# A change to a kernel

A Trainium2 kernel in raw Bass. Each change is traced through the code before it is run; then its result is given, and at the end why.

## The inputs

From the reference program:

~~~python
D_MODEL = 1024
BATCH = 1
SEQ = 1024
DEPTH = 1
DEC_BATCH = 8
DEC_SEQ = 8
PAST_LEN = 2048
PAGE_SIZE = 128
N_HEADS = 8
NOPE_DIM = 64
ROPE_DIM = 32
V_HEAD = 64
Q_LORA = 384
KV_LORA = 256
ATTN_WIDTH = N_HEADS * V_HEAD
CONV_CH = 512
CONV_K = 31
IN_WIDTH = Q_LORA + KV_LORA + ROPE_DIM + 2 * CONV_CH
MIX_WIDTH = ATTN_WIDTH + CONV_CH
D_FF = ((8 * D_MODEL // 3 + 255) // 256) * 256
PLE_DIM = 256
ROPE_THETA = 10000.0
Q_BLOCK = 128
EPS = 1e-6
NEG_INF = -1e30
SCALE = 1.0 / math.sqrt(NOPE_DIM + ROPE_DIM)
kernel_name = "hymba_conformer_mla_decoder_step"
F32 = jnp.float32
_drawn_inputs = setup_inputs
def setup_inputs(seed: int = 0) -> dict:
    key = jax.random.key(seed)
    ks = iter(jax.random.split(key, 48))
    def nrm(shape, scale=1.0):
        return jax.random.normal(next(ks), shape, F32) * scale
    def gain(n):
        return 1.0 + nrm((DEPTH, n), 0.05)
    n_pages = PAST_LEN // PAGE_SIZE
    n_used = DEC_BATCH * n_pages
    n_pool = n_used + n_used // 4
    page_table = jax.random.permutation(next(ks), n_pool)[:n_used].reshape(DEC_BATCH, n_pages).astype(jnp.int32)
    return {
        "x_prompt": nrm((BATCH, SEQ, D_MODEL)),
        "x_sample": nrm((DEC_BATCH, DEC_SEQ, D_MODEL)),
        "cache_ckv": nrm((DEPTH, n_pool, PAGE_SIZE, KV_LORA)),
        "cache_kpe": nrm((DEPTH, n_pool, PAGE_SIZE, ROPE_DIM)),
        "state_conv": nrm((DEPTH, DEC_BATCH, CONV_K - 1, CONV_CH), 0.5),
        "page_table": page_table,
        "p_prompt": nrm((DEPTH, BATCH, SEQ, PLE_DIM)),
        "p_sample": nrm((DEPTH, DEC_BATCH, DEC_SEQ, PLE_DIM)),
        "norm_mix": gain(D_MODEL),
        "w_in": nrm((DEPTH, D_MODEL, IN_WIDTH), D_MODEL ** -0.5),
        "q_lora_norm": gain(Q_LORA),
        "w_uq": nrm((DEPTH, Q_LORA, N_HEADS * (NOPE_DIM + ROPE_DIM)), Q_LORA ** -0.5),
        "kv_norm": gain(KV_LORA),
        "w_uk": nrm((DEPTH, KV_LORA, N_HEADS * NOPE_DIM), KV_LORA ** -0.5),
        "w_uv": nrm((DEPTH, KV_LORA, N_HEADS * V_HEAD), KV_LORA ** -0.5),
        "q_nope_norm": gain(NOPE_DIM),
        "k_nope_norm": gain(NOPE_DIM),
        "q_pe_norm": gain(ROPE_DIM),
        "k_pe_norm": gain(ROPE_DIM),
        "conv_w": nrm((DEPTH, CONV_K, CONV_CH), CONV_K ** -0.5),
        "conv_b": nrm((DEPTH, CONV_CH), 0.02),
        "conv_ln_g": gain(CONV_CH),
        "conv_ln_b": nrm((DEPTH, CONV_CH), 0.02),
        "norm_out_attn": gain(ATTN_WIDTH),
        "norm_out_conv": gain(CONV_CH),
        "w_out": nrm((DEPTH, MIX_WIDTH, D_MODEL), MIX_WIDTH ** -0.5),
        "norm_ffn": gain(D_MODEL),
        "w_gate": nrm((DEPTH, D_MODEL, D_FF), D_MODEL ** -0.5),
        "w_up": nrm((DEPTH, D_MODEL, D_FF), D_MODEL ** -0.5),
        "w_down": nrm((DEPTH, D_FF, D_MODEL), D_FF ** -0.5),
        "norm_ple": gain(D_MODEL),
        "w_ple_gate": nrm((DEPTH, D_MODEL, D_MODEL), D_MODEL ** -0.5),
        "w_ple_proj": nrm((DEPTH, PLE_DIM, D_MODEL), PLE_DIM ** -0.5),
    }
def setup_inputs(seed=0):
    import zlib
    import numpy as np
    out = dict(_drawn_inputs(seed))
    spreads = {}
    factors = {'q_pe_norm': 6.385,
     'conv_ln_b': 5.203,
     'norm_ple': 8.0,
     'q_nope_norm': 4.556,
     'k_nope_norm': 3.422}
    for name, (base, spread) in spreads.items():
        noise = np.random.default_rng([zlib.crc32(name.encode()), seed]).standard_normal(out[name].shape)
        drawn = base * np.exp(spread * noise) if base else spread * noise
        out[name] = __import__('jax').numpy.asarray(drawn.astype(out[name].dtype))
    for name, factor in factors.items():
        out[name] = (out[name] * factor).astype(out[name].dtype)
    return out
~~~

## The kernel

This version passes the check below. Parts that the changes do not touch are left out, as marked.

~~~python
from contextlib import ExitStack, contextmanager
import numpy as np
import concourse.bass as bass
from concourse import mybir
P = 128
DM = 1024
SEQ = 1024
NSEQ, TQ = 8, 8
NS = NSEQ * TQ
PAST, PAGE = 2048, 128
NPAGE = PAST // PAGE
NH, DN, DR, DV = 8, 64, 32, 64
DQ = DN + DR
QL, KL = 384, 256
CC, CK = 512, 31
HIST = CK - 1
# ... lines 17 to 22 left out
TILES = SEQ // P
NT = TILES + 1
NTOK = SEQ + NS
KC = DM // P
LC = KL // P
CCH = CC // P
# ... lines 29 to 38 left out
DN_BANKS = {p: ((6, 7, 2, 5), (3, 4, 1, 0))[i % 2] for i, p in enumerate(DN_PRODUCTS)}
# ... lines 40 to 43 left out
DN_EVAC = {tile: i + 1 for i, tile in enumerate(DN_TILES)}
DN_DONE = {tile: i + 1 for i, tile in enumerate(tile for tile in DN_TILES if tile[1] != 3)}
DN_RING, DN_LEAD = 6, 3
STEPS = TILES * NH // 2
SPLITS = [(0, -1), (0, 1), (1, -1), (1, 1), (0, 0), (1, 0)]
# ... lines 49 to 55 stand in the diff
HT = 64
NHT = NTOK // HT
PAIRS = DFF // P
TH = NTOK // 2
# ... lines 60 to 86 left out
UNITS = [(0, 0), (1, 0), (0, 1), (1, 1), (0, 2), (1, 2), (2, 0), (2, 1), (2, 2), (3, 0), (3, 1), (3, 2)]
NU = len(UNITS)
# ... lines 89 to 104 left out
COLS = {}
for _n, _k in (("norm_out_attn", 4), ("norm_out_conv", 4), ("norm_ffn", 8),
               ("norm_ple", 8), ("conv_b", 4)):
    COLS[_n] = (sum(k for _, k in COLS.values()), _k)
NCOL = sum(k for _, k in COLS.values())
class Chain:
    def __init__(self, eng, sem):
        self.eng, self.sem, self.base, self.n = eng, sem, 0, 0
    def link(self, ins):
        self.n += 1
        ins.then_inc(self.sem, 1)
        self.eng.wait_ge(self.sem, self.base + self.n)
    @contextmanager
    def loop(self, count, per):
        before = self.n
# ... lines 120 to 124 left out
def build(nc, A, O):
    ctx = ExitStack()
    with ctx:
# ... lines 128 to 132 left out
        ident = sb("ident", [P, P])
        mhalf = sb("mhalf", [P, 4 * NH])
        gcol = sb("gcol", [P, NCOL])
        unit_out = sb("unit_out", [1, 3])
# ... lines 137 to 156 left out
        eps_n = sb("eps_n", [P, 3 * NH])
# ... lines 158 to 167 left out
        tapw = sb("tapw", [P, CCH, CK])
# ... lines 169 to 177 left out
        glu_s = sb("glu_s", [P, CCH, NSEQ, HIST + TQ])
# ... lines 179 to 193 left out
        class Region:
# ... lines 195 to 200 left out
            def take_split(self, name, *shape):
                at = self.at
                self.take(*shape)
                part = window(name, at, shape, F32R)
                return part.bitcast(F32), part
# ... lines 206 to 232 left out
        prod = R.take(YQ, TQ, CK)
# ... lines 234 to 239 left out
        tap_rows = R.take(CC)[0:CK, :]
        gain_rows = R.take(P)[0:NCOL, :]
        R = Region(y0_at)
        y0 = R.take(SEQ)
        y_s = R.take(CCH, NSEQ, TQ)
        glu_start = R.at
        glu = R.take(CCH, HIST + SEQ)
# ... lines 247 to 266 left out
        glu_new = R.take(CCH, NS)
# ... lines 268 to 307 left out
        ms_k = R.take(NPAGE, NH)
        rstd_k = R.take(NPAGE, NH)
# ... lines 310 to 328 left out
        qT_lo_r = [Region(h * SEQ).take_split(f"qT_lo{h}", SEQ)[1] for h in range(NH)]
        kT_lo_r = [Region(lo_at + h * SEQ).take_split(f"kT_lo{h}", SEQ)[1] for h in range(NH)]
# ... lines 331 to 333 left out
        prob = [R.take(SEQ), glu_s[:, :, :, :].rearrange("p a b c -> p (a b c)")[:, 0:SEQ]]
        spare = [TILES * NH * P, R.at, s_self_end + 2 * SEQ, kpe_end]
        assert TILES * NH * P + 512 <= lo_at and R.at + 512 <= y0_at - 2 * P and 2 * PT0 <= 2 * SEQ + 4 * 512 and PT0 <= 2 * SEQ and s_self_end + 2 * SEQ + 512 <= cw_end and kpe_end + 512 <= arena_cols
        R = Region(s_self_end)
        k_hi = [[R.take_split(f"k_hi1{hp}", SEQ) for hp in range(2)]]
        q_hi = [[[Region(spare[2 * hp + a]).take_split(f"q_hi1{hp}{a}", 512) for a in range(2)] for hp in range(2)]]
        R = Region(cw_end)
        k_hi.append([R.take_split(f"k_hi0{hp}", SEQ) for hp in range(2)])
# ... lines 342 to 358 left out
        def y_of(c):
            return y0 if c == 0 else glu[:, c - 1, 0:SEQ]
        def pair_at(name, at, *shape):
            return window(name, at, shape, F32), window(name + "_r", at, shape, F32R)
        def split_at(name, at, *shape):
            part = window(name, at, shape, F32R)
            return part.bitcast(F32), part
        F = {}
        for i, name in enumerate(("B11", "B12", "B21", "B22")):
# ... lines 368 to 415 left out
        dn_raw = [window(f"dn_raw{i}", at, (2, HALF), F32) for i, at in enumerate(slot_at)]
        dn_lo_r = [window(f"dn_lo{i}", at, (2, HALF), F32R) for i, at in enumerate(slot_at)]
        dn_hi = [split_at(f"dn_hi{i}", at + 2 * HALF, 2, HALF) for i, at in enumerate(slot_at)]
# ... lines 419 to 431 left out
        w_pg = [window(f"w_pg{i}", at, (KC // 2, DM), F32) for i, at in enumerate(pg_at)]
        w_pg_lo_r = [window(f"w_pg_lo{i}", at, (KC // 2, DM), F32R) for i, at in enumerate(pg_at)]
# ... lines 434 to 448 left out
        def s_(name):
            if name not in S:
                S[name] = sem(name)
            return S[name]
# ... lines 453 to 512 left out
        def nt_dve_mean(dve, stage, n, rows, col):
            dve.wait_ge(s_(stage + "_sumsq"), n)
            nc.vector.tensor_scalar(st(col + 1)[0:rows], st(col)[0:rows], 1.0 / DM, EPS, ALU.mult,
                                    ALU.add).then_inc(s_(stage + "_ms"), 1)
# ... lines 517 to 520 left out
        def nt_pool(pool, stage, n, rows, col):
            pool.wait_ge(s_(stage + "_ms"), n)
            nc.gpsimd.tensor_tensor(st(col + 2)[0:rows], st(col + 1)[0:rows], mhalf[0:rows, 0:1],
                                    ALU.pow).then_inc(s_(stage + "_rstd"), 1)
# ... lines 525 to 530 left out
        def nt_dve_gain(dve, stage, n, rows, bank, gain, out):
            dve.wait_ge(s_(stage + "_xT"), n)
            g0 = COLS[gain][0] if isinstance(gain, str) else gain
# ... lines 534 to 558 left out
        def b_sum(engine, name):
            what, part = name[0:2], name[2:]
# ... lines 561 to 563 left out
        def b_low(engine, name):
            what, part = name[0:-1], name[-1]
            return engine.tensor_tensor(b_cols(B_lo[what], part), b_cols(B_full[what], part), b_cols(B_hi[what][0], part), ALU.subtract)
# ... lines 567 to 581 left out
        GLU_BANK = [2 + 2 * (j % 3) for j in range(NU)]
        block = ctx.enter_context(nc.Block())
        @block.sync
        def _(sp):
# ... lines 586 to 596 left out
            for name in COLS:
                c0, k = COLS[name]
# ... lines 599 to 664 left out
            sp.wait_ge(s_("yT_done"), 1 + CCH)
# ... lines 666 to 674 left out
            def store_act(g, s):
# ... lines 676 to 678 left out
                else:
                    sp.dma_start(act_mid[bass.ds(g, 1), 1:3].rearrange("a b p n -> p (a b) n"),
                                 act_v[1][:, 0:SEQ].rearrange("p (b n) -> p b n", n=HALF)).then_inc(s_("act_stored1"), 16)
                sp.dma_start(act_s_mid[bass.ds(g, 1), s].rearrange("a p n -> (a p) n"), act_v[s][:, SEQ:NTOK]).then_inc(s_(f"act_stored{s}"), 16)
# ... lines 683 to 746 left out
            for i, name in enumerate(("P1", "P2", "P6", "P7")):
# ... lines 748 to 784 left out
            for j, t in enumerate(PLE_TILES):
# ... lines 786 to 806 left out
        def _(pool):
            ch = Chain(pool, s_("pool_own"))
            ch.link(nc.gpsimd.memset(ident[:, :], 0.0))
            nc.gpsimd.affine_select(out=ident[:, :], in_=ident[:, :], compare_op=ALU.not_equal, fill=1.0,
                                    base=0, pattern=[[-1, P]], channel_multiplier=1).then_inc(s_("pool_consts"), 1)
            nc.gpsimd.memset(mhalf[:, :], -0.5)
            for i, n in enumerate((QL, KL, DR)):
                nc.gpsimd.memset(inv_n[:, i:i + 1], 1.0 / n)
            nc.gpsimd.memset(eps_n[:, 0:NH], DN * EPS)
            nc.gpsimd.memset(eps_n[:, NH:2 * NH], DR * EPS)
            ch.link(nc.gpsimd.memset(eps_n[:, 2 * NH:3 * NH], DN * EPS))
            ch.link(nc.gpsimd.memset(glu[:, :, 0:HIST], 0.0))
# ... lines 819 to 828 left out
            def power(out, ms, count):
                return nc.gpsimd.tensor_tensor(out, ms, mhalf[0:ms.shape[0], 0:count], ALU.pow)
            def stat_x(t):
                r = rows_of(t)
                pool.wait_ge(s_("row_sumsq"), t + 1)
                ch.link(nc.gpsimd.tensor_scalar(st(9 + t)[0:r], st(t)[0:r], 1.0 / DM, EPS, ALU.mult, ALU.add))
                power(st(18 + t)[0:r], st(9 + t)[0:r], 1).then_inc(s_("row_rstd"), 1)
            def mean_eps(ms, sums, inv):
                ch.link(nc.gpsimd.tensor_tensor(ms, sums, inv, ALU.mult))
                ch.link(nc.gpsimd.tensor_scalar(ms, ms, EPS, None, ALU.add))
# ... lines 839 to 843 left out
            def stat_qk(i):
                r = rows_of(SEQ_TILES[i])
                pool.wait_ge(s_("qk_sums"), 2 * i + 1)
                ch.link(nc.gpsimd.tensor_tensor(st(132, 16)[0:r], st(108, 16)[0:r], eps_n[0:r, 0:16], ALU.add))
                power(st(156, 16)[0:r], st(132, 16)[0:r], 16).then_inc(s_("rstd_qk"), 1)
                pool.wait_ge(s_("qk_sums"), 2 * i + 2)
                ch.link(nc.gpsimd.tensor_tensor(st(148, 8)[0:r], st(124, 8)[0:r], eps_n[0:r, 16:24], ALU.add))
# ... lines 851 to 858 left out
            def taps_sample(i):
# ... lines 860 to 863 left out
                rows = bass.AP(tensor=g.tensor, offset=g.offset, ap=[list(d) for d in g.ap] + [[1, CK]])
                w = tapw[:, c, :].unsqueeze(1).unsqueeze(1).to_broadcast([P, YQ, TQ, CK])
# ... lines 866 to 895 left out
            pool.wait_ge(s_("ys_prod"), 4 * CCH)
# ... lines 897 to 899 left out
            nc.gpsimd.tensor_copy(ident_r, ident[:, :]).then_inc(s_("self_place"), 1)
# ... lines 901 to 922 left out
            def low_q(b):
                pool.wait_ge(s_("w_high"), W_HIGH(f"cq{b}"))
                nc.gpsimd.tensor_tensor(cq(cw_lo_r, b), q_of(b), cq(cw_hi, b), ALU.subtract).then_inc(s_("w_low_pool"), 1)
            pool.wait_ge(s_("w_high"), W_HIGH("cw"))
            nc.gpsimd.tensor_tensor(cw_lo_r[:, :, :, QC:CW - QC], w_uk[:, :, :].rearrange("p k (a n) -> p k a n", a=2), cw_hi[:, :, :, QC:CW - QC], ALU.subtract)
            low_q(0)
            low_q(1)
# ... lines 930 to 932 left out
            nc.gpsimd.tensor_tensor(ident2, ident[:, 0:NS], ident[:, NS:2 * NS], ALU.add).then_inc(s_("self_place"), 1)
            def ln_pool(n, rows):
                pool.wait_ge(s_("var_ready"), n)
                nc.gpsimd.tensor_tensor(st(6)[0:rows], st(7)[0:rows], mhalf[0:rows, 0:1], ALU.pow).then_inc(s_("rstd_ln"), 1)
            def mix_pool(n, rows):
                pool.wait_ge(s_("msm_ready"), n)
                nc.gpsimd.tensor_tensor(st(22, 2)[0:rows], st(20, 2)[0:rows], mhalf[0:rows, 0:2], ALU.pow).then_inc(s_("rstd_m"), 1)
            def weight_sum(name, s):
                r = A_raw[s]
                out, a, b, op = {"S3": (s3t, r["A11"], r["A21"], ALU.subtract), "S1": (r["A21"], r["A21"], r["A22"], ALU.add),
# ... lines 943 to 949 left out
                weight_sum("S1", s)
                pool.wait_ge(s_("s_sums"), 4 * n + 2)
                weight_sum("S2", s)
            def last_sum(n, s, ready):
# ... lines 954 to 970 stand in the diff
                if j + 1 < NT:
                    ln_pool(j + 2, rows_of(OUT_TILES[j + 1]))
                    mix_pool(j + 2, rows_of(OUT_TILES[j + 1]))
                if j == NT - 1:
# ... lines 975 to 999 left out
            for j, t in enumerate(PLE_TILES):
                nt_pool(pool, "c", NT + j + 1, rows_of(t), 0)
        @block.scalar
        def _(act):
# ... lines 1004 to 1023 left out
            def sigmoid(j):
                n = GBLOCKS[UNITS[j][1]][1]
                act.wait_ge(s_("gate_half"), j + 1)
                if j >= 2:
                    act.wait_ge(s_("glu_ready"), j - 1)
# ... lines 1029 to 1034 left out
            nc.scalar.activation(unit_out[:, 0:1], ident[0:1, 0:1], ACT.Sigmoid)
# ... lines 1036 to 1064 left out
            act.dma_start(rope[:, 0:TILES, :], A["rope"][0:SEQ, :].rearrange("(t p) n -> p t n", p=P)).then_inc(s_("gains"), 16)
            act.dma_start(rope[0:NS, TILES, :], A["rope"][SEQ:NTOK, :]).then_inc(s_("gains"), 16)
# ... lines 1067 to 1071 left out
            for a in range(2):
                last = nc.scalar.activation(glu_s[:, :, 4 * a:4 * a + 4, 0:HIST],
                                            ps[:, a, 0:CCH * 120].rearrange("p (c b n) -> p c b n", b=4, n=HIST), ACT.Copy)
# ... lines 1075 to 1079 left out
            for j in range(7, NU):
# ... lines 1081 to 1107 left out
            act.wait_ge(s_("glu_ready"), NU)
# ... lines 1109 to 1113 left out
            for t in range(1, NT):
                square_z(t)
                if t == 1:
                    act.wait_ge(s_("unit_done"), NU)
# ... lines 1118 to 1134 left out
            def qT_copy(i):
# ... lines 1136 to 1139 left out
                nc.scalar.activation(dst, src, ACT.Copy, scale=gq_col[0:DQ, :]).then_inc(s_("qT_ready"), 1)
# ... lines 1141 to 1165 left out
                if i >= 1:
                    act.wait_ge(s_("qkv_done"), QKV(i, 3))
                    nc.scalar.activation(V[:, SEQ_TILES[i], :], ps[:, V_BANK, :], ACT.Copy).then_inc(s_("v_ready"), 1)
                    kT_copy(i - 1)
# ... lines 1170 to 1176 stand in the diff
                h = 2 * c + hp
                if a < 0:
                    v, raw = k_hi[(c + 1) % 2][hp][1], kT[:, h, :, :]
                else:
                    v, raw = q_hi[(c + 1) % 2][hp][a][1], qT[:, h, 4 * a:4 * a + 4, :]
                nc.scalar.activation(v[0:DQ, :], raw.rearrange("p t n -> p (t n)"), ACT.Copy).then_inc(s_("qk_high"), 1)
            def expo(g, k):
# ... lines 1184 to 1188 left out
                nc.scalar.activation(prob_of(g, k)[:, 0:cols], s_view(g, k)[:, 0:cols],
                                     ACT.Exp, bias=nmax_of(g, k), accum_out=st(sum_at(c, g, i, hp))).then_inc(s_("prob_ready"), 1)
# ... lines 1191 to 1233 left out
            def soft_exp(b, s):
                act.wait_ge(s_("s_shift"), b + 1)
                nc.scalar.activation(p_tok, s_tok[s], ACT.Exp).then_inc(s_("ptok_ready"), 1)
# ... lines 1237 to 1241 left out
            def page_square(b, g):
                n, (kc, qc) = NPAGE * b + g, OUT_COLS(b)
                bank = K0 + 2 * (n % 2)
                act.wait_ge(s_("k_done"), n + 1)
                if n >= 2:
                    act.wait_ge(s_("ksum_done"), n - 1)
                if b >= 1:
# ... lines 1249 to 1254 stand in the diff
            def high_wo(k):
                act.wait_ge(s_("out_proj_loaded"), 16)
                if k == 4:
                    act.wait_ge(s_("pv_s_done"), NSEQ - 1)
                if k == 5:
                    act.wait_ge(s_("k_done"), NPAGE * NSEQ)
                nc.scalar.activation(wo_hi_r[k], w_out[:, k, :], ACT.Copy, scale=gcol[:, COLS["norm_out_attn"][0] + k:COLS["norm_out_attn"][0] + k + 1])\
# ... lines 1262 to 1291 left out
            def high_b(name):
                what, part = name[0:-1], name[-1]
                nc.scalar.activation(b_cols(B_hi[what][1], part), b_cols(B_full[what], part), ACT.Copy).then_inc(s_("b_high"), 1)
            def high_a(name, s):
                a_high(name, s).then_inc(s_("a_high"), 1)
            def seq_act(b, s):
                for g in range(NPAGE):
                    n = NPAGE * b + g
                    if g % 2 == 0 and n // 2 + 1 < NPAGE * NSEQ // 2:
                        high_pair(n // 2 + 1)
                    if b == NSEQ - 1 and g == NPAGE - 1:
                        high_m(0, 0)
                        high_m(0, 1)
# ... lines 1305 to 1310 stand in the diff
                            last = nc.scalar.activation(q_bd[j * DR:(j + 1) * DR, :, j, :].rearrange("p b (h q) -> p b h q", q=TQ),
                                                        qT_s[DN:DQ, :, :].rearrange("p h (b q) -> p b h q", q=TQ), ACT.Copy)
                        last.then_inc(s_("abs_ready"), 1)
                    if g % 4 == 1 and n >= 4:
                        kpe_copy(b if g > 1 else b - 1, g // 4 - 1 if g > 1 else 3)
# ... lines 1316 to 1341 left out
            nc.scalar.activation(unit_out[:, 2:3], ident[0:1, 0:1], ACT.Exp)
# ... lines 1343 to 1512 left out
            for j, t in enumerate(PLE_TILES):
# ... lines 1514 to 1526 left out
        def _(dve):
# ... lines 1528 to 1542 left out
            def glu_mult(j):
                c, b = UNITS[j]
                at, n = GBLOCKS[b]
                dve.wait_ge(s_("sig_ready"), j + 1)
                dve.wait_ge(s_("unit_done"), j + 1)
                m = min(n, SEQ - at)
                last = nc.vector.tensor_tensor(glu[:, c, HIST + at:HIST + at + m], ps[:, GLU_BANK[j], 0:m], sig[j % 2][:, 0:m], ALU.mult)
# ... lines 1550 to 1556 stand in the diff
                    if c is None:
                        return
                    if k == 0:
                        if c >= 1:
                            dve.wait_ge(s_("y_ready_c"), c)
                        dve.wait_ge(s_("glu_ready"), 1 + max(j for j, (cc, _) in enumerate(UNITS) if cc <= c))
                        ins = nc.vector.tensor_scalar(y_of(c), glu[:, c, 0:SEQ], tapw[:, c, 0:1], gcol[:, c + COLS["conv_b"][0]:c + COLS["conv_b"][0] + 1],
                                                      ALU.mult, ALU.add)
                    else:
                        ins = nc.vector.scalar_tensor_tensor(y_of(c), glu[:, c, k:k + SEQ], tapw[:, c, k:k + 1], y_of(c), ALU.mult, ALU.add)
                    if k == CK - 1:
                        ins.then_inc(s_("y_ready_c"), 1)
                    else:
                        ch.link(ins)
            def sum_sample(i):
# ... lines 1572 to 1575 left out
                nc.vector.tensor_scalar(out, out, gcol[:, c + COLS["conv_b"][0]:c + COLS["conv_b"][0] + 1], None, ALU.add).then_inc(s_("ys_summed"), 1)
# ... lines 1577 to 1585 left out
            nc.vector.tensor_copy(gcol[:, :], ps[:, CONST_BANK, 0:NCOL])
            nc.vector.tensor_copy(tapw[:, :, :], ps[:, CONST_BANK, 32:32 + CCH * CK].rearrange("p (c k) -> p c k", k=CK)).then_inc(s_("consts_ready"), 1)
# ... lines 1588 to 1623 left out
            def rotate(out1, out2, x1, x2_, cos, sin, a, b, c, d):
# ... lines 1625 to 1629 left out
                return nc.vector.tensor_tensor(out2, c, d, ALU.add)
# ... lines 1631 to 1653 left out
            dve.wait_ge(s_("consts_ready"), 1)
# ... lines 1655 to 1687 left out
            def rope_q(i):
# ... lines 1689 to 1691 left out
                part = qh[r, :, DN:DQ]
                ch.link(nc.vector.tensor_tensor(part, part, g_qpe[r, :].unsqueeze(1).to_broadcast([n, NH, DR]), ALU.mult))
# ... lines 1694 to 1734 left out
            sum_sample(4 * CCH - 1)
            dve.wait_ge(s_("abs_done"), 2)
            nc.vector.tensor_tensor(s_self[0:NS, :, :, :].rearrange("p h b q -> p h (b q)"),
                                    ps[0:NS, 2, :].rearrange("p (h n) -> p h n", h=NH),
                                    self_mask[:, :].unsqueeze(1).to_broadcast([NS, NH, NS]), ALU.add).then_inc(s_("self_ready"), 1)
# ... lines 1740 to 1764 left out
            for k in range(STEPS):
                first = k >= 1 and k % TILES == 0
                if 0 < k % TILES < TILES - 1:
                    wide_copy(k - 1)
                if first:
# ... lines 1770 to 1773 left out
                if first:
# ... lines 1775 to 1801 left out
            def out_lat(b, s):
# ... lines 1803 to 1806 left out
                ch.link(nc.vector.tensor_tensor(st(104), st(102), st(103), ALU.add))
                ch.link(nc.vector.reciprocal(st(105), st(104)))
                nc.vector.tensor_scalar(o_lat, ps[:, O_BANK, 0:KL], st(105), None, ALU.mult).then_inc(s_("olat_ready"), 1)
            def out_latT(b, s):
                dve.wait_ge(s_("olT_done"), b + 1)
                for c in range(LC):
                    last = nc.vector.tensor_copy(oT_lat[:, c, :, bass.ds(b, 1), :].rearrange("p h a q -> p (h a) q"),
# ... lines 1814 to 1820 stand in the diff
                nc.vector.tensor_tensor(s_tok[s][:, 4 * q:4 * q + 4, :], s_part.rearrange("p g h q -> p g (h q)"),
                                        ps[:, PE_BANK, 0:4 * NS].rearrange("p (g n) -> p g n", n=NS), ALU.add).then_inc(s_("sc_used"), 1)
            def last_quad(b, s):
                quad(b, s, 3)
                ch.link(nc.vector.tensor_copy(s_tok[s][:, NPAGE, :].rearrange("p (h q) -> p h q", q=TQ),
# ... lines 1826 to 1831 left out
            def low_wo(k):
                dve.wait_ge(s_("w_high"), W_HIGH(f"wo{k}"))
                nc.vector.scalar_tensor_tensor(wo_lo_r[:, k, :], w_out[:, k, :], gcol[:, COLS["norm_out_attn"][0] + k:COLS["norm_out_attn"][0] + k + 1],
# ... lines 1835 to 1842 left out
            def centre(i):
                t, r = OUT_TILES[i], slice(0, rows_of(OUT_TILES[i]))
                if i == 0:
                    dve.wait_ge(s_("yT_ready"), 1 + CCH)
# ... lines 1847 to 1850 left out
            def variance(i):
                r = slice(0, rows_of(OUT_TILES[i]))
                dve.wait_ge(s_("var_sumsq"), i + 1)
                nc.vector.tensor_scalar(st(7)[r], st(24)[r], 1.0 / CC, EPS, ALU.mult, ALU.add).then_inc(s_("var_ready"), 1)
            def layer_norm(i):
# ... lines 1856 to 1860 left out
                nc.vector.tensor_tensor(conv_n[r, :], conv_n[r, :], ln_b[r, :], ALU.add).then_inc(s_("ln_ready"), 1)
            def mix_stat(i):
                r = slice(0, rows_of(OUT_TILES[i]))
                dve.wait_ge(s_("mix_sumsq"), i + 1)
                nc.vector.tensor_scalar(st(20, 2)[r], st(16, 2)[r], 1.0 / CC, EPS, ALU.mult, ALU.add).then_inc(s_("msm_ready"), 1)
# ... lines 1866 to 1874 left out
            def residual(i):
# ... lines 1876 to 1884 left out
                for part in parts:
                    last = nc.vector.tensor_tensor(x2[r, t, :], ps[part, OUT[i % 2]:OUT[i % 2] + 2, :].rearrange("p a n -> p (a n)"), x2[r, t, :], ALU.add)
                    if part != parts[-1]:
                        ch.link(last)
                last.then_inc(s_("x2_ready"), 1)
            def gain_h(i):
# ... lines 1891 to 1893 left out
                g0 = COLS["norm_ffn"][0]
                for b in range(2):
                    for th, at, r0, r1 in h_pieces(i):
                        rows = ps[:, 4 + b, :].rearrange("p (k c) -> p k c", c=P)[:, :, r0:r1]
                        g = gcol[:, g0 + 4 * b:g0 + 4 * b + 4].unsqueeze(2).to_broadcast([P, 4, r1 - r0])
# ... lines 1899 to 1912 left out
            def seq_dve(b, s, prev):
                for g in range(NPAGE):
# ... lines 1915 to 1919 left out
                        if b == NSEQ - 1:
                            low_m(0, 0)
                            low_m(0, 1)
                    dve.wait_ge(s_("ksq_ready"), NPAGE * b + g + 1)
# ... lines 1924 to 1930 stand in the diff
                    if g in (7, 11):
                        quad(b, s, q - 1)
                    if prev and g == 1:
                        max_three(b - 1, 1 - s)
# ... lines 1935 to 2046 left out
            def result(out, bank, add):
                nc.vector.tensor_tensor(two(out), bank_pair(bank), two(add), ALU.add).then_inc(s_("c_done"), 1)
# ... lines 2049 to 2121 left out
            def act_sums(g):
                halves = [act_v[s][:, 0:SEQ].rearrange("p (a n) -> p a n", n=HALF) for s in range(2)]
                dve.wait_ge(s_("act_ready"), 2 * g + 2)
                dve.wait_ge(s_("mid_stored"), 32 * g + 16)
                nc.vector.tensor_tensor(act_sum[:, 0, :], halves[0][:, 1, :], halves[1][:, 1, :], ALU.add).then_inc(s_("sum_ready"), 1)
# ... lines 2127 to 2204 left out
            def last_act_sums():
                halves = [act_v[s][:, 0:SEQ].rearrange("p (a n) -> p a n", n=HALF) for s in range(2)]
                dve.wait_ge(s_("act_ready"), PAIRS)
                dve.wait_ge(s_("mid_stored"), 32 * KT - 16)
                nc.vector.tensor_tensor(act_sum[:, 0, :], halves[0][:, 1, :], halves[1][:, 1, :], ALU.add).then_inc(s_("sum_ready"), 1)
# ... lines 2210 to 2215 left out
            def part_h4(j, b):
# ... lines 2217 to 2220 left out
                g0 = COLS["norm_ple"][0] + 4 * b
                ch.link(nc.vector.tensor_tensor(h4_full[:, k, 0:n], rows, gcol[:, g0:g0 + 4].unsqueeze(2).to_broadcast([P, 4, n]), ALU.mult))
# ... lines 2223 to 2230 left out
            def gated(j, h, count):
# ... lines 2232 to 2235 left out
                nc.vector.tensor_tensor(y_out[s][r, w], sg[r, w], x2[r, t, w], ALU.add).then_inc(s_("y_ready"), 1)
            def add_block(p, t, half, n):
                tile, w = OUT_TILES[4 * half + t], slice(n * HALF, (n + 1) * HALF)
                return nc.vector.tensor_tensor(x2[:, tile, w], x2[:, tile, w], ps[:, DN_BANKS[p][t], :], ALU.add)
            def add_sample(p):
                rows, w = slice(0, NS), slice(DN_SAMPLE[p] * HALF, (DN_SAMPLE[p] + 1) * HALF)
                dve.wait_ge(s_("dn_done"), DN_DONE[p, "s"])
                ch.link(nc.vector.tensor_tensor(x2[rows, TILES, w], x2[rows, TILES, w], ps[rows, DN_S_BANK[p], :], ALU.add))
                nc.vector.tensor_tensor(x2[rows, TILES, w], x2[rows, TILES, w], ps[NS:P, DN_S_BANK[p], :], ALU.add).then_inc(s_("dn_evac"), 1)
            def add_tile(p, t, part):
# ... lines 2246 to 2252 left out
                for i in range(2 * part, min(2 * part + 2, len(blocks))):
                    last = add_block(p, t, *blocks[i])
                if 2 * part + 2 >= len(blocks):
# ... lines 2256 to 2263 left out
            for i, (p, k) in enumerate(DN_STEPS):
# ... lines 2265 to 2286 left out
            for j, t in enumerate(PLE_TILES):
# ... lines 2288 to 2292 left out
                if t == TILES:
# ... lines 2294 to 2296 left out
                    nc.vector.tensor_tensor(sg[0:NS, :], sg[0:NS, :], ps[0:NS, 3:5, :].rearrange("p a n -> p (a n)"), ALU.add).then_inc(s_("s_done"), 1)
# ... lines 2298 to 2310 left out
        def _(pe):
# ... lines 2312 to 2326 left out
            def turn_x(t):
                r = rows_of(t)
                pe.wait_ge(s_("a_xn"), t + 1)
                if t == 3:
                    pe.wait_ge(s_("consts_ready"), 1)
# ... lines 2332 to 2336 left out
            def turn_side():
                pe.wait_ge(s_("consts"), 16 * (len(COLS) + 1))
                tr(ps[:, CONST_BANK, 0:NCOL], gain_rows, ident[0:NCOL, 0:NCOL])
                for c in range(CCH):
                    last = tr(ps[:, CONST_BANK, 32 + c * CK:32 + (c + 1) * CK], tap_rows[:, c * P:(c + 1) * P], ident[0:CK, 0:CK])
                last.then_inc(s_("side_turned"), 1)
            def high_first(j, u, between=(), behind=(), side=False):
                c, b = UNITS[j]
                at, n = GBLOCKS[b]
                part = 0 if (c, u) == (0, 1) else c + 1
# ... lines 2347 to 2350 left out
                pe.wait_ge(s_("w_high"), 1 + part)
# ... lines 2352 to 2357 left out
                pe.wait_ge(s_("w_low_dve"), 1 + part)
# ... lines 2359 to 2366 left out
            def unit(j, u):
                c, b = UNITS[j]
                at, n = GBLOCKS[b]
                if u == 1:
                    pe.wait_ge(s_("w_low_dve"), 1 if c == 0 else c + 2)
                    pe.wait_ge(s_("token_split"), GTILES[b])
                    pe.wait_ge(s_("glu_ready"), j - 2)
# ... lines 2374 to 2377 left out
            fill(7, ident[:, :], ident[:, :], 11)
            turn_x(0)
            turn_x(1)
            fill(7, ident[:, :], ident[:, :], 6)
# ... lines 2382 to 2396 left out
            for a in range(2):
                for c in range(CCH):
                    last = tr(ps[:, a, c * 120:(c + 1) * 120], hist[a][0:120, c * P:(c + 1) * P], ident[0:120, 0:120])
            last.then_inc(s_("side_turned"), 1)
            for j in range(5, NU):
                unit(j, 1)
                unit(j, 0)
            def latent(i):
# ... lines 2405 to 2407 left out
                if i < 2:
                    pe.wait_ge(s_("glu_ready"), NU - 1)
# ... lines 2410 to 2412 left out
                for b, (c0, n) in enumerate(ZCOLS):
# ... lines 2414 to 2417 left out
            def turn_c(i):
# ... lines 2419 to 2424 left out
                for k in range(LAT):
                    src = cqn[0:r, k * P:(k + 1) * P] if k < 3 else ckvn[0:r, (k - 3) * P:(k - 2) * P]
                    last = tr(ps[:, CT_BANK + k // 3, (k % 3) * P:(k % 3) * P + r], src, ident[0:r, 0:r])
                last.then_inc(s_("tokens_turned"), 1)
            latent(0)
            pe.wait_ge(s_("glu_ready"), NU)
            for c in range(CCH):
                tr(ps[0:HIST, GOUT_BANK, c * P:(c + 1) * P], glu[:, c, SEQ:SEQ + HIST], ident[:, :])
            for c in range(CCH):
                last = tr(ps[0:NS, GOUT_BANK + 1, c * P:(c + 1) * P], glu_new[:, c, :], ident[:, :])
# ... lines 2435 to 2460 left out
            def turn_qk(i):
# ... lines 2462 to 2469 left out
                for h in range(NH):
                    last = tr(ps[0:DQ, QT_BANK + h // 4, (h % 4) * P:(h % 4) * P + r], qh[0:r, h, :], ident[0:r, 0:r])
# ... lines 2472 to 2480 left out
                for h in range(NH):
                    last = tr(ps[0:DQ, KT_BANK + h // 4, (h % 4) * P:(h % 4) * P + r], kh[0:r, h, :], ident[0:r, 0:r])
# ... lines 2483 to 2505 left out
            for h in range(NH):
                for k in range(LC):
                    last = tr(ps[0:DN, 2 + h // 2, (h % 2) * KL + k * P:(h % 2) * KL + (k + 1) * P], w_uk[:, k, h * DN:(h + 1) * DN], ident[:, :])
# ... lines 2509 to 2538 left out
            def wide_T(k):
# ... lines 2540 to 2546 left out
                for j in range(i + 1):
                    last = tr(ps[:, 5 + j // 4, (j % 4) * P:(j % 4 + 1) * P], prob_of(1, k)[:, j * P:(j + 1) * P], ident[:, :])
# ... lines 2549 to 2551 left out
            def short_T(k):
# ... lines 2553 to 2558 left out
                for j in range(i + 1):
                    last = tr(ps[:, 7, j * P:(j + 1) * P], prob_of(0, k)[:, j * P:(j + 1) * P], ident[:, :])
# ... lines 2561 to 2575 left out
            def out_T(n):
# ... lines 2577 to 2579 left out
                for k in range(4):
                    last = tr(ps[:, 7, k * P:(k + 1) * P], oT[:, k * P:(k + 1) * P], ident[:, :])
# ... lines 2582 to 2619 left out
            def pair_T(p):
                b, g = 2 * p // NPAGE, 2 * p % NPAGE
                s = b % 2
                if g in PART_PAGES:
                    part = PART_PAGES.index(g)
                    pe.wait_ge(s_(f"slot_loaded{3 * s + part}"), PART_LOADS[part] * (b // 2 + 1) + (16 if part == 2 else 0))
                if p >= 2:
                    pe.wait_ge(s_("clo_ready"), p - 1)
                for j in range(2):
                    for k in range(LC):
                        last = tr(ps[:, PT_BANK + p % 2, (j * LC + k) * P:(j * LC + k + 1) * P], pages[s][:, g + j, k * P:(k + 1) * P], ident[:, :])
                last.then_inc(s_("ctr_done"), 1)
            def kpe_T(b, q):
                out = ps[:, KPE_BANK(b, q), KPE_AT:KPE_AT + P]
                tr(out, kpe[b % 2][:, 4 * q:4 * q + 4, :].rearrange("p g r -> p (g r)"), ident[:, :]).then_inc(s_("kpT_done"), 1)
# ... lines 2635 to 2713 left out
            def chunk_T(b, c):
                if b >= 0:
                    pe.wait_ge(s_("ksq_ready"), NPAGE * b + NPAGE)
                pe.wait_ge(s_("y_ready_c"), c + 1)
                for t in range(TILES):
                    last = tr(ps[:, 2 + t // 4, (t % 4) * P:(t % 4 + 1) * P], y_of(c)[:, t * P:(t + 1) * P], ident[:, :])
                last.then_inc(s_("yT_done"), 1)
            def max_T(b):
                pe.wait_ge(s_("mpart_ready"), b + 1)
                mm(ps[0:NS, O_BANK, 0:P], m_part, ident[:, :], start=True, stop=True).then_inc(s_("max_done"), 1)
            def max_B(b):
                pe.wait_ge(s_("mrow_ready"), b + 1)
                mm(ps[:, O_BANK, P:P + NS], m_row[0:NS, :], ident[0:NS, 0:NS], start=True, stop=True).then_inc(s_("max_done"), 1)
            def pv(b, s):
                pe.wait_ge(s_("ptok_ready"), b + 1)
                for g in range(NPAGE + 1):
                    h = slice(NS * (g % 2), NS * (g % 2) + NS)
# ... lines 2731 to 2736 stand in the diff
                last.then_inc(s_("olT_done"), 1)
            pair_T(0)
            out_T(NH - 1)
            chunk_T(-1, 0)
            pe.wait_ge(s_("ys_summed"), 4 * CCH)
            pe.wait_ge(s_("o_evac"), NH)
            for c in range(CCH):
                last = tr(ps[0:NS, O_BANK, c * P:(c + 1) * P], y_s[:, c, :, :].rearrange("p b q -> p (b q)"), ident[:, :])
# ... lines 2745 to 2779 left out
            def first(n, name, bank):
                b = RIGHT[name]
                pe.wait_ge(s_("a_split"), FIRST_A(n, LEFT[name]))
                for c, part in enumerate("AB"):
                    low = "low " + b + part
# ... lines 2785 to 2787 left out
            first(0, "P1", 0)
            pe.wait_ge(s_("x2_ready"), NT - 1)
            first(0, "P2", 6)
            pe.wait_ge(s_("x2_ready"), NT)
            first(1, "P1", 2)
            h_T(NT - 1)
            pe.wait_ge(s_("p1_copied"), 1)
            first(1, "P2", 0)
            pe.wait_ge(s_("p1_copied"), 2)
            first(0, "P3", 2)
            pe.wait_ge(s_("c_hT"), NT)
            first(0, "P6", 4)
            pe.wait_ge(s_("c_done"), FIRST_C(0, "C11"))
            first(0, "P5", 6)
            pe.wait_ge(s_("c_done"), FIRST_C(1, "C11"))
            first(0, "P7", 0)
            pe.wait_ge(s_("c_done"), FIRST_C(0, "U2"))
            first(0, "P4", 4)
            pe.wait_ge(s_("c_done"), FIRST_C(0, "V5"))
            first(1, "P6", 6)
            pe.wait_ge(s_("c_done"), FIRST_C(0, "C12"))
            first(1, "P5", 2)
            pe.wait_ge(s_("c_done"), FIRST_C(0, "U3"))
            first(1, "P7", 0)
            pe.wait_ge(s_("c_done"), FIRST_C(1, "U2"))
            first(1, "P3", 6)
            pe.wait_ge(s_("c_done"), FIRST_C(0, "C21"))
            first(1, "P4", 4)
# ... lines 2816 to 2837 left out
            def p_T(j):
                r = rows_of(PLE_TILES[j])
                pe.wait_ge(s_(f"p_loaded{j % 2}"), 16 * (j // 2 + 1))
                for k in range(PLE // P):
                    last = tr(ps[:, PP_BANK[j], k * P:k * P + r], p_in[j % 2][0:r, k * P:(k + 1) * P], ident[0:r, 0:r])
# ... lines 2843 to 2866 left out
            for i, (p, k) in enumerate(DN_STEPS):
# ... lines 2868 to 2896 left out
            for j, t in enumerate(PLE_TILES):
# ... lines 2898 to 2939 left out
_INS = ["x_prompt", "x_sample", "cache_ckv", "cache_kpe", "state_conv", "page_table", "p_prompt", "p_sample",
        "norm_mix", "w_in", "q_lora_norm", "w_uq", "kv_norm", "w_uk", "w_uv", "q_nope_norm", "k_nope_norm",
        "q_pe_norm", "k_pe_norm", "conv_w", "conv_b", "conv_ln_g", "conv_ln_b", "norm_out_attn", "norm_out_conv",
        "w_out", "norm_ffn", "w_gate", "w_up", "w_down", "norm_ple", "w_ple_gate", "w_ple_proj"]
_OUTS = [(1, SEQ, DM), (NSEQ, TQ, DM), (1, 1, SEQ, KL), (1, 1, SEQ, DR), (1, 1, HIST, CC),
         (1, NSEQ, TQ, KL), (1, NSEQ, TQ, DR), (1, NSEQ, HIST, CC)]
def rope_rows():
    pos = np.concatenate([np.arange(SEQ), np.tile(PAST + np.arange(TQ), NSEQ)]).astype(np.float32)
# ... lines 2948 to 2950 left out
def kernel(**inputs):
# ... lines 2952 to 2963 left out
    outs = [nc.dram_tensor(f"out_{i}", shape, _mybir.dt.float32, kind="ExternalOutput").ap() for i, shape in enumerate(_OUTS)]
# ... lines 2965 to 2967 left out
~~~

## The check

Each version is built for the chip and then run in the instruction-level simulator with its race detector on. The run must end, and the outputs must be finite and agree with the reference within bounds. A version can fail by a data race, a semaphore race, a deadlock, NaN or inf, wrong values, a read of memory that it has not written, or a refusal by the build. The simulator fills memory that was never written with NaN and refuses most reads of bytes that still belong to an earlier tile. The race detector takes semaphore waits and drains, with what follows from them, as order. Queue order serves between TensorE's matmuls and transposes, except in the row-tile case below; on another engine it does not order a compute instruction's write after an earlier compute instruction's read, whatever the distance. It also counts as data races, when nothing orders them, two engines on one PSUM bank and 32-partition quadrant, reads included; two matmuls from different row tiles of one tiling mode into one bank and quadrant; and two Pool instructions in which different Q7 cores both read or both write the same 16 partitions, the cores being counted from each operand's start partition. A wait on an engine's compute instruction covers its earlier compute instructions. Most reads of SBUF or PSUM bytes last written under another tensor's name are refused, padding included.

## Change 1, to the kernel above

~~~diff
--- before.py
+++ after.py
@@ -49,7 +49,8 @@
 SPLIT_FOR = {(1, 0): 2, (0, 0): 5, (1, 1): 4, (0, 1): 6}
 PART_PAGES = (0, 4, 8)
 STAT_PAGES = ((0, 4), (4, 8), (8, 12), (12, 14), (14, 16))
-NSTAT = len(STAT_PAGES)
+NSTAT = 4
+POOL_CHUNKS, POOL_TAPS = 2, 11
 FIRST_TAP_PAGES = (0, 1, 2, 4, 5, 6, 8, 9, 10, 12, 13, 14)
 TAP_PAGES = (4, 6, 8, 9, 9, 9, 10, 13, 14)
 PART_LOADS = (4 * 16, (4 + NPAGE) * 16, 8 * 16)
@@ -954,17 +955,35 @@
                 pool.wait_ge(s_("s_sums"), 4 * n + 3)
                 pool.wait_ge(s_("a_split"), ready)
                 weight_sum("S4", s)
-            for b in range(NSEQ):
-                for q, (g0, g1) in enumerate(STAT_PAGES):
-                    pool.wait_ge(s_("msk_ready"), NSTAT * b + q + 1)
-                    nc.gpsimd.tensor_tensor(rstd_k[:, g0:g1, :], ms_k[:, g0:g1, :],
-                                            mhalf[:, 0:(g1 - g0) * NH].rearrange("p (g h) -> p g h", h=NH), ALU.pow).then_inc(s_("rstdk_ready"), 1)
-                    if q == 0 and 1 <= b < NSEQ - 1:
-                        low_q(b + 1)
-                    if b == NSEQ - 1 and q == 0:
-                        ln_pool(1, P)
-                    if b == NSEQ - 1 and q == 1:
-                        mix_pool(1, P)
+            pool.wait_ge(s_("consts_ready"), 1)
+            pool.wait_ge(s_("glu_ready"), NU)
+            def pool_taps(first, last):
+                for i in range(first, min(last, POOL_CHUNKS * CK)):
+                    c, k = CCH - POOL_CHUNKS + i // CK, i % CK
+                    w = tapw[:, c, k:k + 1]
+                    if k == 0:
+                        pool.wait_ge(s_("y_ready_c"), c)
+                        bias = gcol[:, c + COLS["conv_b"][0]:c + COLS["conv_b"][0] + 1]
+                        ins = nc.gpsimd.tensor_scalar(y_of(c), glu[:, c, 0:SEQ], w, bias, ALU.mult, ALU.add)
+                    else:
+                        ins = nc.gpsimd.scalar_tensor_tensor(y_of(c), glu[:, c, k:k + SEQ], w, y_of(c), ALU.mult, ALU.add)
+                    if k == CK - 1:
+                        ins.then_inc(s_("y_ready_c"), 1)
+                    else:
+                        ch.link(ins)
+            for b in range(NSEQ - 1):
+                pool_taps(POOL_TAPS * b, POOL_TAPS * b + 3)
+                if 1 <= b:
+                    low_q(b + 1)
+                pool_taps(POOL_TAPS * b + 3, POOL_TAPS * (b + 1))
+            for q, (g0, g1) in enumerate(STAT_PAGES):
+                pool.wait_ge(s_("msk_ready"), q + 1)
+                nc.gpsimd.tensor_tensor(rstd_k[:, g0:g1, :], ms_k[:, g0:g1, :],
+                                        mhalf[:, 0:(g1 - g0) * NH].rearrange("p (g h) -> p g h", h=NH), ALU.pow).then_inc(s_("rstdk_ready"), 1)
+                if q == 0:
+                    ln_pool(1, P)
+                if q == 1:
+                    mix_pool(1, P)
             ln_pool(2, P)
             mix_pool(2, P)
             for j in range(1, NT):
@@ -1170,7 +1189,7 @@
             act.wait_ge(s_("abs_done"), 1)
             nc.scalar.activation(w_ukT, ps[0:DN, 2:6, :].rearrange("p a (h c) -> p (a h) c", c=KL), ACT.Copy).then_inc(s_("abs_ready"), 1)
             kT_copy(NT - 1)
-            nc.scalar.activation(unit_out[:, 1:2], ident[0:1, 0:1], ACT.Exp)
+            nc.scalar.preload_act_table_set("natural_log_exp_and_others")
             act.wait_ge(s_("qT_ready"), NT)
             def high_qk(c, p):
                 hp, a = SPLITS[p]
@@ -1249,6 +1268,12 @@
                     act.wait_ge(s_("sc_used"), 4 * (b - 1) + g // 4 + 1)
                 nc.scalar.activation(ksq[n % 2].rearrange("p (a n) -> p a n", a=2), ps[:, bank:bank + 2, kc], ACT.Square)
                 nc.scalar.activation(s_raw[:, g, :].rearrange("p (a n) -> p a n", a=2), ps[:, bank:bank + 2, qc], ACT.Copy).then_inc(s_("ksq_ready"), 1)
+            def page_root(b, q):
+                act.wait_ge(s_("ksum_done"), NPAGE * b + 4 * q + 4)
+                part = rstd_k[:, 4 * q:4 * q + 4, :]
+                nc.scalar.activation(part, ms_k[:, 4 * q:4 * q + 4, :], ACT.Ln, bias=eps_n[:, 0:1]).then_inc(s_("msk_log"), 1)
+                act.wait_ge(s_("msk_log"), 4 * b + q + 1)
+                nc.scalar.activation(part, part, ACT.Exp, scale=-0.5).then_inc(s_("rstdk_ready"), 1)
             def kpe_copy(b, q):
                 act.wait_ge(s_("kpT_done"), 4 * b + q + 1)
                 nc.scalar.activation(kpeT, ps[:, KPE_BANK(b, q), KPE_AT:KPE_AT + P], ACT.Copy).then_inc(s_("kpT_ready"), 1)
@@ -1305,6 +1330,10 @@
                     if g == 7 and b >= 1:
                         soft_exp(b - 1, 1 - s)
                     page_square(b, g)
+                    if b < NSEQ - 1 and g in (5, 9, 13):
+                        page_root(b, (g - 5) // 4)
+                    if b >= 1 and g == 1:
+                        page_root(b - 1, 3)
                     if b == 0 and g in (0, 1):
                         act.wait_ge(s_("self_place"), 4)
                         for j in (2 * g, 2 * g + 1):
@@ -1550,7 +1579,7 @@
                 if m < n:
                     last = nc.vector.tensor_tensor(glu_new[:, c, :], ps[:, GLU_BANK[j], m:n], sig[j % 2][:, m:n], ALU.mult)
                 last.then_inc(s_("glu_ready"), 1)
-            tap_list = iter([(c, k) for c in range(CCH) for k in range(CK)])
+            tap_list = iter([(c, k) for c in range(CCH - POOL_CHUNKS) for k in range(CK)])
             def taps(count):
                 for _ in range(count):
                     c, k = next(tap_list, (None, None))
@@ -1814,7 +1843,7 @@
                                                  ps[:, O_BANK, c * NS:(c + 1) * NS].rearrange("p (h q) -> p h q", q=TQ))
                 last.then_inc(s_("olT_ready"), 1)
             def quad(b, s, q):
-                dve.wait_ge(s_("rstdk_ready"), NSTAT * b + (q + 1 if q < 3 else NSTAT))
+                dve.wait_ge(s_("rstdk_ready"), NSTAT * b + (q + 1 if q < 3 or b < NSEQ - 1 else len(STAT_PAGES)))
                 dve.wait_ge(s_("sc_done"), 4 * b + q + 1)
                 ch.link(nc.vector.tensor_tensor(s_part, s_raw[:, 4 * q:4 * q + 4, :].rearrange("p g (h q) -> p g h q", q=TQ),
                                                 rstd_k[:, 4 * q:4 * q + 4, :].unsqueeze(3).to_broadcast([P, 4, NH, TQ]), ALU.mult))
@@ -1924,7 +1953,7 @@
                     nc.vector.reduce_sum(ms_k[:, g, :], ksq[g % 2].rearrange("p (h d) -> p h d", d=DN), AXX)\
                         .then_inc(s_("ksum_done"), 1)
                     for g0, g1 in STAT_PAGES:
-                        if g == g1 - 1:
+                        if b == NSEQ - 1 and g == g1 - 1:
                             dve.wait_ge(s_("ksum_done"), NPAGE * b + g + 1)
                             nc.vector.tensor_scalar(ms_k[:, g0:g1, :], ms_k[:, g0:g1, :], 1.0, DN * EPS,
                                                     ALU.mult, ALU.add).then_inc(s_("msk_ready"), 1)
@@ -2731,6 +2760,8 @@
                     last = mm(ps[h, O_BANK, 0:KL + 1], p_tok[:, g, :], pages[s][:, g, :], start=(g < 2), stop=(g >= NPAGE - 1))
                 last.then_inc(s_("pv_s_done"), 1)
             def lat_T(b):
+                if b == 0:
+                    pe.wait_ge(s_("self_place"), 5)
                 pe.wait_ge(s_("olat_ready"), b + 1)
                 for k in range(LC):
                     last = mm(ps[:, O_BANK, k * NS:(k + 1) * NS], o_lat[:, k * P:(k + 1) * P], ident2, start=True, stop=True)
~~~

### Trace

1. The hunks, in order.
   - Constants: NSTAT goes from 5 to 4. POOL_CHUNKS=2 and POOL_TAPS=11 are new.
   - Pool: the per-sequence `rstd_k` loop is replaced by conv taps for c=2,3 (y, glu, tapw, gcol; `y_ready_c`, `pool_own`) with `low_q` between them. The five-part power step remains for sequence 7 only.
   - ScalarE: the dummy Exp becomes a table preload.
   - ScalarE: `page_root` is added (ms_k, rstd_k, eps_n; `ksum_done`, `msk_log`, `rstdk_ready`).
   - ScalarE: calls at g=5, 9, 13, and at g=1 of the next sequence.
   - VectorE: the tap list covers c=0,1 only.
   - VectorE: the `quad` threshold changes.
   - VectorE: `msk_ready` work only at b=7.
   - PE: `lat_T(0)` waits `self_place` 5.

2. Does the root have the right value? The old path was `ms_k*1.0 + DN*EPS`, then power -0.5. The new path is Ln with `bias=eps_n[:, 0:1]`, then Exp with `scale=-0.5`, giving (sum+DN*EPS)^-0.5. Pool sets `eps_n[:, 0:NH]` to DN*EPS, so column 0 is right. The bias is a [P,1] SBUF operand. The Trainium skill names a set holding both exp and ln, and says that cheap functions appear in every set, so the values hold. The write of eps_n is ordered through Pool's later `self_place`, on which ScalarE waits for 4 at b=0, g=0.

3. Counts of `rstdk_ready`. Sequence b<7 gives 4b+1..4b+3 at g=5, 9, 13 and 4b+4 at (b+1, 1). The last ScalarE increment, `page_root(6,3)` at (7,1), reaches 28. Pool then adds five, to 33. `quad` waits for 4b+q+1 when b<7; at b=7 for 29, 30, 31, and 28+5=33 for q=3. All agree with the pages each covers.

4. Can Pool's first increment mix with ScalarE's 28th? Pool waits `msk_ready` 1, set by VectorE at b=7, g=3 after `ksq_ready` 116. ScalarE issues `page_square(7,3)` after `page_root(6,3)`, and a wait on an engine's compute instruction covers its earlier compute instructions. The two sources are therefore ordered, and `msk_ready` runs 1..5 against waits q+1.

5. `msk_log`: the k-th Ln brings it to k; (b,q) waits 4b+q+1. For (0,0) that is 1, for (0,3) at (1,1) it is 4, for (6,3) it is 28. The in-place Exp is ordered after Ln.

6. Reuse of ms_k. VectorE rewrites page 12 of b+1 after `ksq_ready` 16(b+1)+13, whose ScalarE instruction follows `page_root(b,3)` at (b+1,1). Page 0 of b+1 is rewritten after `page_square(b+1,0)`, behind `page_root(b,0)`. Reads precede overwrites.

7. Reuse of rstd_k. `page_root(b,0)` waits `ksum_done` 16b+4, by a VectorE instruction that follows `quad(b-1,0)`. The quads at g=7 and 11 are visible; the place of the last quad is left out. `page_root(b,3)` waits 16b+16, later still. Ordered as far as the lines show.

8. Does VectorE wait on ScalarE in a circle? The last quad of b-1 needs `page_root(b-1,3)` after `page_square(b,1)`. That square waits `ksum_done` 16b, complete at the end of b-1, and a PE product. The same quad also needs `sc_done`, for which the page-3 `kpe_copy(b-1,3)` is also issued at g=1, after the square. So the old graph already went through that point, and `page_root`'s own wait (16b) is satisfied there. At g=5, 9 and 13 the counts 16b+4, +8, +12 equal `page_square`'s own requirement of n-1. No cycle.

9. Taps on Pool. For i=0, c=2: wait `y_ready_c` 2, then `y_of(2)=glu[:,1,0:SEQ]`, which VectorE's c=1 taps read; the wait on their last tap closes that. i=30 increments to 3; i=31, c=3, waits 3 and overwrites glu[:,2], read by Pool itself. i=61 increments to 4. Other taps are linked through `pool_own`. VectorE's increments 1, 2 precede Pool's 3 by the wait. All operands start at partition 0, so the Q7 cores keep to their own partitions.

10. First reads: tapw and gcol come from VectorE, closed by `consts_ready`; glu by `glu_ready` NU; its HIST columns by Pool's linked memset. Operands are SBUF, as GpSimd requires. The Trainium skill does not say whether scalar_tensor_tensor is available on GpSimd; this stays a small build risk.

11. Deadlock between taps and `low_q`? Pool blocks at b=0 until VectorE finishes c=1, and `low_q(2)` follows 14 taps. PE needs it for sequence 2, so c=1 must finish before sequence 2 stalls VectorE. The calls of `taps` are left out. The page lists hold 12 for the first sequence and 9 for others; at one tap each, 12+7*9=75 of 124, leaving at least 49 earlier. c=1 would then end by the 62nd, within b=1, page 4. That is in time, though the per-call count is unseen. `low_q(1)` stands before the loop.

12. Chunk order at the far end: Pool's 62 taps end at b=5, after `low_q(6)`. PE's `chunk_T(b,c)` calls are left out; at 9 taps per sequence c=3 used to end near the last sequences, so a wait before b=6 is unlikely. After taps, `low_q(7)` is at b=6, covering all sequences.

13. `low_q` loses the `msk_ready` gate. It still waits `w_high` for `cq(b+1)`; the high part of the same columns cannot be overwritten by ScalarE until the PE products with them end. Its exact place is left out, but that wait also orders Pool after ScalarE's earlier `k_done` waits.

14. Removed cover: `ident2` used to reach PE through Pool's rstd chain. The new `self_place` 5 replaces it. ScalarE's threshold of 4 precedes, and `ident2`'s increment comes later in Pool's order, which fits 5; not every increment is shown.

15. Weighing: semaphore totals, buffer reuse and the new root are closed. The riskiest access is Pool's overwrite of glu[:,1], closed by `pool.wait_ge(s_("y_ready_c"), c)`. The residual risks are the deadlock of step 11 and operation support on GpSimd. The forecast is a pass.

Verdict before the run: it passes the check (chance of passing: 74 in 100).

### Result

The version was refused by the build.

~~~text
ValueError: I-4551: Engine Pool is invalid for TensorScalarPtr instruction. Must be DVE. A scalar_tensor_tensor runs only on the Vector engine (DVE), and the compiler refuses the program. Use nc.vector.scalar_tensor_tensor
  line 2996, in kernel: build(nc, args, outs)
  line 807, in build: @block.gpsimd
  line 975, in _: pool_taps(POOL_TAPS * b, POOL_TAPS * b + 3)
  line 969, in pool_taps: ins = nc.gpsimd.scalar_tensor_tensor(y_of(c), glu[:, c, k:k + SEQ], w, y_of(c), ALU.mult, ALU.add)
~~~

## Trying a fix

Step 10 names it: message line 969 puts `scalar_tensor_tensor` on Pool, which only DVE accepts. Separate multiply and add need product space, which the dead part of `glu[:, c - 1]` supplies. `msk_log` also asks for one semaphore beyond the passing kernel's; `msk_ready`, idle until b=7, can carry it.

~~~diff
--- before.py
+++ after.py
@@ -51,5 +51,6 @@
 STAT_PAGES = ((0, 4), (4, 8), (8, 12), (12, 14), (14, 16))
 NSTAT = 4
-POOL_CHUNKS, POOL_TAPS = 2, 11
+POOL_CHUNKS, POOL_TAPS = 2, 66
+POOL_CUTS = (0, 527, 790, 922, 988, 1021, SEQ)
 FIRST_TAP_PAGES = (0, 1, 2, 4, 5, 6, 8, 9, 10, 12, 13, 14)
 TAP_PAGES = (4, 6, 8, 9, 9, 9, 10, 13, 14)
@@ -959,14 +960,20 @@
             pool.wait_ge(s_("glu_ready"), NU)
             def pool_taps(first, last):
-                for i in range(first, min(last, POOL_CHUNKS * CK)):
-                    c, k = CCH - POOL_CHUNKS + i // CK, i % CK
+                blocks = len(POOL_CUTS) - 1
+                for i in range(first, min(last, POOL_CHUNKS * blocks * CK)):
+                    c, part, k = CCH - POOL_CHUNKS + i // (blocks * CK), i // CK % blocks, i % CK
+                    lo, hi = POOL_CUTS[part], POOL_CUTS[part + 1]
+                    out, src = y_of(c)[:, lo:hi], glu[:, c, lo + k:hi + k]
                     w = tapw[:, c, k:k + 1]
                     if k == 0:
-                        pool.wait_ge(s_("y_ready_c"), c)
+                        if part == 0:
+                            pool.wait_ge(s_("y_ready_c"), c)
                         bias = gcol[:, c + COLS["conv_b"][0]:c + COLS["conv_b"][0] + 1]
-                        ins = nc.gpsimd.tensor_scalar(y_of(c), glu[:, c, 0:SEQ], w, bias, ALU.mult, ALU.add)
+                        ins = nc.gpsimd.tensor_scalar(out, src, w, bias, ALU.mult, ALU.add)
                     else:
-                        ins = nc.gpsimd.scalar_tensor_tensor(y_of(c), glu[:, c, k:k + SEQ], w, y_of(c), ALU.mult, ALU.add)
-                    if k == CK - 1:
+                        product = glu[:, c - 1, hi:hi + hi - lo]
+                        ch.link(nc.gpsimd.tensor_scalar(product, src, w, None, ALU.mult))
+                        ins = nc.gpsimd.tensor_tensor(out, product, out, ALU.add)
+                    if k == CK - 1 and part == blocks - 1:
                         ins.then_inc(s_("y_ready_c"), 1)
                     else:
@@ -978,5 +985,5 @@
                 pool_taps(POOL_TAPS * b + 3, POOL_TAPS * (b + 1))
             for q, (g0, g1) in enumerate(STAT_PAGES):
-                pool.wait_ge(s_("msk_ready"), q + 1)
+                pool.wait_ge(s_("msk_ready"), NSTAT * (NSEQ - 1) + q + 1)
                 nc.gpsimd.tensor_tensor(rstd_k[:, g0:g1, :], ms_k[:, g0:g1, :],
                                         mhalf[:, 0:(g1 - g0) * NH].rearrange("p (g h) -> p g h", h=NH), ALU.pow).then_inc(s_("rstdk_ready"), 1)
@@ -1272,6 +1279,6 @@
                 act.wait_ge(s_("ksum_done"), NPAGE * b + 4 * q + 4)
                 part = rstd_k[:, 4 * q:4 * q + 4, :]
-                nc.scalar.activation(part, ms_k[:, 4 * q:4 * q + 4, :], ACT.Ln, bias=eps_n[:, 0:1]).then_inc(s_("msk_log"), 1)
-                act.wait_ge(s_("msk_log"), 4 * b + q + 1)
+                nc.scalar.activation(part, ms_k[:, 4 * q:4 * q + 4, :], ACT.Ln, bias=eps_n[:, 0:1]).then_inc(s_("msk_ready"), 1)
+                act.wait_ge(s_("msk_ready"), 4 * b + q + 1)
                 nc.scalar.activation(part, part, ACT.Exp, scale=-0.5).then_inc(s_("rstdk_ready"), 1)
             def kpe_copy(b, q):
~~~

Pool keeps its taps in accepted forms. Products end by column 1054 = HIST + SEQ; `pool_own` orders them; 186 steps a chunk match `POOL_TAPS` 66. Semaphores return to the passing kernel's number: Ln takes `msk_ready` to 28, VectorE to 33, ordered by `ksq_ready` 116, and Pool waits for 29 to 33. The remaining risks are the deadlock of step 11 and the left-out users of the `glu` tail. Chance of passing: 76 in 100.

The patched version passed the check.

The pass confirms that Pool takes the split taps and that the products in the dead part of `glu` disturb nothing checked; the patched version was not run on a chip. It cures the fault and keeps Pool's taps. It gives up the one-instruction tap and works in six blocks. Moving the Ln count to `msk_ready` was not tested alone, and whether `msk_log` would exceed the supply rests on left-out lines.

## Why change 1 failed

The rule comes from the build's message: a scalar_tensor_tensor is accepted only on the Vector engine. Before the change every conv tap of this form was issued as `nc.vector.scalar_tensor_tensor` in `taps`, so the rule was kept. Shapes, semaphores and buffers play no part in this refusal, which comes while the instruction is being built.

On a chip. The build refuses this version, so no program exists and nothing reaches a chip.

The trace in hindsight. Step 10 touched the deciding line and let it go as "a small build risk", and step 15 then forecast a pass. The memory of the operands was checked, but whether the engine takes the instruction was left open and priced as small.

The printed code gave a hint rather than proof: each printed Pool compute instruction of the first version is a `memset`, `affine_select`, `tensor_copy` or `tensor_tensor`, or a `tensor_scalar` with immediates. The printed `scalar_tensor_tensor` calls, in `taps` and `low_wo`, go to `nc.vector`. A form new to its engine deserved the first place among the risks.

Step 11 spent its length on a possible deadlock, and its count took one tap per entry of the page lists without a printed line for it. The patched version keeps each chunk's end in the same sequence and passed, so that deadlock did not occur there. The pass also agrees with the `page_root` reasoning of steps 2 to 4, 6 and 7. The semaphore of step 5 was replaced, while its order of Ln before Exp was kept.

Steps 1 and 5 named `msk_log` without counting it against the supply of semaphores, which the Trainium skill's page "Trainium Architecture — The Big Picture" gives as 256 per NeuronCore. No printed message faults it.

To carry over. When a change moves work to another engine, check each instruction form for that engine before any ordering. A scalar_tensor_tensor moved from VectorE to Pool is refused by the build, even where the operands all lie in SBUF.
